# A change to a kernel

A Trainium2 kernel in Tile. Each change is traced through the code before it is run; then its result is given, and at the end why.

## The inputs

From the reference program:

~~~python
D_MODEL = 1024
BATCH = 1
SEQ = 512
DEPTH = 1
GRID_W = 64
CTX_LEN = 256
MLA_HEADS = 8
QK_NOPE = 64
QK_ROPE = 32
QK_HEAD = QK_NOPE + QK_ROPE
V_HEAD = 64
Q_LORA = 256
KV_LORA = 128
AXIS_DIM = QK_ROPE // 2
ROPE_BASE = 10000.0
Q_BLOCK = 128
MLA_WIDTH = MLA_HEADS * V_HEAD
GMLP_GROUPS = 8
GMLP_GROUP_DIM = 64
GMLP_WIDTH = GMLP_GROUPS * GMLP_GROUP_DIM
CHUNK = 128
D_MIX = MLA_WIDTH + GMLP_WIDTH
KV_COLS = KV_LORA + QK_ROPE
Q_START = KV_COLS
U_START = KV_COLS + Q_LORA
V_START = U_START + GMLP_WIDTH
IN_COLS = V_START + GMLP_WIDTH
D_FF = 2816
N_MOD = 9
EPS = 1e-6
kernel_name = "hymba_mla_gmlp_macaron_dit_layer"
_drawn_inputs = setup_inputs
def setup_inputs(seed: int = 0) -> dict:
    key = jax.random.key(seed)
    ks = jax.random.split(key, 26)
    f32 = jnp.float32
    def dense(k, shape, fan_in, gain=1.0):
        return jax.random.normal(k, shape, f32) * (gain * fan_in ** -0.5)
    def gain_vec(k, shape):
        return 1.0 + 0.02 * jax.random.normal(k, shape, f32)
    L = DEPTH
    return {
        "x": jax.random.normal(ks[0], (BATCH, SEQ, D_MODEL), f32),
        "c": jax.random.normal(ks[1], (BATCH, D_MODEL), f32),
        "ctx": jax.random.normal(ks[2], (BATCH, CTX_LEN, D_MODEL), f32),
        "c_ctx": jax.random.normal(ks[3], (D_MODEL,), f32),
        "w_ada": dense(ks[4], (L, D_MODEL, N_MOD * D_MODEL), D_MODEL, 0.5),
        "b_ada": 0.02 * jax.random.normal(ks[5], (L, N_MOD * D_MODEL), f32),
        "norm1_w": gain_vec(ks[6], (L, D_MODEL)),
        "ffn1_w1": dense(ks[7], (L, D_MODEL, D_FF), D_MODEL),
        "ffn1_w3": dense(ks[8], (L, D_MODEL, D_FF), D_MODEL),
        "ffn1_w2": dense(ks[9], (L, D_FF, D_MODEL), D_FF),
        "norm2_w": gain_vec(ks[10], (L, D_MODEL)),
        "w_in": dense(ks[11], (L, D_MODEL, IN_COLS), D_MODEL),
        "q_a_norm_w": gain_vec(ks[12], (L, Q_LORA)),
        "w_uq": dense(ks[13], (L, Q_LORA, MLA_HEADS * QK_HEAD), Q_LORA),
        "kv_a_norm_w": gain_vec(ks[14], (L, KV_LORA)),
        "w_ukv": dense(ks[15], (L, KV_LORA, MLA_HEADS * (QK_NOPE + V_HEAD)), KV_LORA),
        "q_norm_w": gain_vec(ks[16], (L, QK_HEAD)),
        "k_norm_w": gain_vec(ks[17], (L, QK_HEAD)),
        "v_norm_w": gain_vec(ks[18], (L, GMLP_GROUPS, GMLP_GROUP_DIM)),
        "w_s": dense(ks[19], (L, GMLP_GROUPS, CHUNK, CHUNK), CHUNK),
        "b_s": gain_vec(ks[20], (L, GMLP_GROUPS, CHUNK)),
        "w_out": dense(ks[21], (L, D_MIX, D_MODEL), D_MIX),
        "norm3_w": gain_vec(ks[22], (L, D_MODEL)),
        "ffn2_w1": dense(ks[23], (L, D_MODEL, D_FF), D_MODEL),
        "ffn2_w3": dense(ks[24], (L, D_MODEL, D_FF), D_MODEL),
        "ffn2_w2": dense(ks[25], (L, D_FF, D_MODEL), D_FF),
    }
def setup_inputs(seed=0):
    import zlib
    import numpy as np
    out = dict(_drawn_inputs(seed))
    spreads = {}
    factors = {'ctx': 8.0,
     'c_ctx': 2.791,
     'b_ada': 2.837,
     'norm1_w': 8.0,
     'norm2_w': 8.0,
     'q_a_norm_w': 30.691,
     'w_uq': 2.962,
     'kv_a_norm_w': 35.809,
     'q_norm_w': 26.722,
     'k_norm_w': 30.375,
     'v_norm_w': 34.678,
     'b_s': 34.398,
     'norm3_w': 37.916}
    for name, (base, spread) in spreads.items():
        noise = np.random.default_rng([zlib.crc32(name.encode()), seed]).standard_normal(out[name].shape)
        drawn = base * np.exp(spread * noise) if base else spread * noise
        out[name] = __import__('jax').numpy.asarray(drawn.astype(out[name].dtype))
    for name, factor in factors.items():
        out[name] = (out[name] * factor).astype(out[name].dtype)
    return out
~~~

## The kernel

This version passes the check below. Parts that the changes do not touch are left out, as marked.

~~~python
from contextlib import ExitStack
import concourse.bass as bass
import concourse.tile as tile
from concourse import mybir
from concourse.masks import make_identity
# ... lines 6 to 11 stand in the diff
PSUM = bass.MemoryType.PSUM
P = 128
D = 1024
NK = D // P
FF = 2816
NF = FF // P
HEADS = 8
NOPE = 64
ROPE = 32
# ... lines 21 to 28 stand in the diff
NCOLS = 105
def bc(ap, shape):
    return ap.to_broadcast(shape)
class Halves:
    def __init__(self, tiles):
        self.tiles = tiles
# ... lines 35 to 37 left out
class Stream:
    def __init__(self, nc, raw_pool, op_pool, op_bufs, dram):
        self.nc, self.raw_pool, self.op_pool, self.op_bufs, self.dram = nc, raw_pool, op_pool, op_bufs, dram
        self.cur = (-1, None)
    def raw(self, src, i):
        t = self.raw_pool.tile([P, 2048], F32, tag="raw", name=f"raw_{self.nc.next_id()}")
        self.nc.sync.dma_start(t, src[i])
        return t
    def split(self, dst, src, eng=None):
        self.nc.scalar.copy(dst[0], src)
        (eng or self.nc.vector).tensor_sub(dst[1], src, dst[0].bitcast(F32))
        return dst
    def operand(self, src, eng=None, shape=None):
        o = [self.op_pool.tile([P, 512], F32R, tag=f"op{p}", bufs=self.op_bufs, name=f"op{p}_{self.nc.next_id()}") for p in "hl"]
        self.split(o if shape is None else [t.rearrange(shape[0], **shape[1]) for t in o], src, eng)
        return o
# ... lines 54 to 63 stand in the diff
def mm3(nc, out, lhs, rhs, first, last, more=False):
    lh, ll = lhs
    rh, rl = rhs
    nc.tensor.matmul(out, lh, rh, start=first, stop=False, skip_group_check=more)
    nc.tensor.matmul(out, lh, rl, start=False, stop=False, skip_group_check=more)
    nc.tensor.matmul(out, ll, rh, start=False, stop=last, skip_group_check=more)
@with_exitstack
def layer_kernel(ctx: ExitStack, tc: tile.TileContext, xT, cvec, wfirst, wst, wada, wuq, wkpe, cols, wrope, bs, rope, out):
    nc = tc.nc
# ... lines 73 to 81 stand in the diff
    def mm():
        return ps.tile([P, 512], F32, tag="mm", bufs=4, name=f"mm_{nc.next_id()}")
    def bigs(n):
        return [t[:, i, :] for t in [big() for _ in range(n // 2)] for i in range(2)]
# ... lines 86 to 103 left out
    lat = lambda t, k: two(t[:, k, :])[:, :, 0:256]
    cxt = lambda t, k: two(t[:, k, :])[:, :, 256:384]
    parts = ((lat, 512, 0), (cxt, 256, 1))
    def seg_of(g):
        return ((g * 384, 256, 0), (g * 384 + 256, 128, 1))
    hctx = ExitStack()
    with right():
# ... lines 111 to 126 stand in the diff
        nc.sync.dma_start(x[:, k : k + 2, :], xT[:, k : k + 2, :])
    warm = mm()
    for i in range(6):
        nc.tensor.matmul(two(warm[:, :256]), ones, ones2, start=True, stop=True)
    for i in range(4):
        pt = mm()
        nc.tensor.matmul(pt, ones[0:1, :], crow[:, i * 512 : i * 512 + 512], start=True, stop=True)
        nc.scalar.activation(cb[:, i // 2, (i % 2) * 512 : (i % 2) * 512 + 512], pt, AF.Silu)
    nc.vector.tensor_scalar_add(b1, col[:, COL_B : COL_B + 72], 1.0)
    def ada_dot(raw, half, c, which, pool_side=False):
        if pool_side:
            pj = sp.tile([P, D], F32, tag="pjunk", bufs=2, name=f"pjunk_{nc.next_id()}")
# ... lines 139 to 145 stand in the diff
        )
    kinds = [("s", 0), ("a", 0), ("g", 0), ("s", 1), ("a", 1), ("g", 1), ("s", 2), ("a", 2), ("g", 2)]
    def mod_final(j, cs, which):
        kind, i = kinds[j]
        sl = slice(j * NK + cs.start, j * NK + cs.stop)
        a_ = acc[which][:, sl]
        if kind == "s":
            nc.vector.tensor_add(mod_s[i][which][:, cs], a_, col[:, sl])
        elif kind == "a":
            t = fp.tile([P, NK], F32, tag="mt", name=f"mt_{nc.next_id()}")
            nw = (COL_N1, COL_N2, COL_N3)[i]
            nc.vector.tensor_add(t[:, cs], a_, b1[:, sl])
            nc.vector.tensor_mul(mod_a[i][which][:, cs], t[:, cs], col[:, nw + cs.start : nw + cs.stop])
        else:
            nc.vector.tensor_add(mod_g[i][which][:, cs], a_, col[:, sl])
            if i != 1:
                nc.vector.tensor_scalar_mul(mod_g[i][which][:, cs], mod_g[i][which][:, cs], 0.5)
    def ada_raw(i):
        r = st.raw(wada, i)
# ... lines 165 to 169 left out
        for which in range(2 if items[0][0] < 5 else 1):
            for j, d, half in items:
                ada_dot(r, half, j * NK + d, which, i < 8 and which == 1)
            if i < 8:
                for j, d, half in items:
                    mod_final(j, slice(d, d + 1), which)
            elif (i - 8) % 4 == 3:
                mod_final(items[0][0], slice(0, NK), which)
    def rstd_of(pool, ssq, n, bufs=2):
        t = lambda s, b: pool.tile([P, n], F32, tag=f"{s}{n}", bufs=b, name=f"{s}_{nc.next_id()}")
        v, r0, r = t("rv", 1), t("ri", 1), t("rstd", bufs)
        nc.scalar.activation(r0, ssq, AF.Abs_reciprocal_sqrt, bias=epsc, scale=1.0 / D)
        nc.scalar.activation(v, ssq, AF.Identity, bias=epsc, scale=1.0 / D)
# ... lines 183 to 186 left out
    def make_h(pool, k, r, segs, i, oh, ol, o0):
        n = sum(s[1] for s in segs)
        x0 = segs[0][0]
        xr = pool.tile([P, n], F32, tag="xr", name=f"xr_{nc.next_id()}")
        hf = pool.tile([P, n], F32, tag="hf", name=f"hf_{nc.next_id()}")
        nc.gpsimd.tensor_mul(xr[:, :n], x[:, k, x0 : x0 + n], r[:, :n])
        for s0, sn, which in segs:
            nc.scalar.activation(
                hf[:, s0 - x0 : s0 - x0 + sn], xr[:, s0 - x0 : s0 - x0 + sn], AF.Identity,
                bias=mod_s[i][which][:, k : k + 1], scale=mod_a[i][which][:, k : k + 1],
            )
# ... lines 198 to 205 stand in the diff
        nc.scalar.copy(gh, v)
        nc.vector.tensor_sub(gl, v, gh.bitcast(F32))
    def evac_x(pt, dt, segs, i):
# ... lines 209 to 214 left out
    def evac_lat(pt, dt, i):
        nc.vector.scalar_tensor_tensor(lat(x, dt), two(pt), mod_g[i][0][:, dt : dt + 1], lat(x, dt), ALU.mult, ALU.add)
    class SsqAcc:
        def __init__(self, pool, n):
            self.pool, self.n = pool, n
            self.acc = None
        def add(self, dt, x0):
            n = self.n
            first = self.acc is None
            sq = self.pool.tile([P, n], F32, tag="sqa" if first else "sq", name=f"sq_{nc.next_id()}")
            nc.scalar.activation(sq[:, :n], x[:, dt, x0 : x0 + n], AF.Square)
            if first:
                self.acc = sq
            else:
                nc.gpsimd.tensor_add(self.acc[:, :n], self.acc[:, :n], sq[:, :n])
        def done(self):
            pt = mm()
            tc.keep_in_program_order(nc.tensor.matmul(pt[:, : self.n], ones, self.acc[:, : self.n], start=True, stop=True))
            return rstd_of(self.pool, pt[:, : self.n], self.n)
    sacc = sp.tile([P, 768], F32, bufs=1, name="sacc")
    for k in range(NK):
        sq = sacc if k == 0 else sp.tile([P, 768], F32, tag="sqx", bufs=3, name=f"sq0_{k}")
# ... lines 237 to 239 left out
    pts = [mm(), mm()]
# ... lines 241 to 243 left out
    rs = [rstd_of(sp, pts[0], 512, 1)]
    pts1 = sp.tile([P, 256], F32, bufs=1, name="ssqx")
    nc.scalar.copy(pts1, pts[1][:, :256])
    def first_h(k, which):
        sel, n, _ = parts[which]
        xa = sp.tile([P, 512], F32, tag="sg", name=f"xa0_{which}_{k}")
# ... lines 250 to 252 left out
        nc.scalar.activation(sel(hh, k), v, AF.Identity, bias=s_)
        nc.vector.scalar_tensor_tensor(sel(hl, k), v, s_, sel(hh, k).bitcast(F32), ALU.add, ALU.subtract)
    pbs = bigs(4) + [mm() for _ in range(4)]
    for k in range(NK):
        ada_raw(k)
        rw = raws.tile([P, 2048], F32, tag="raw", name=f"raw0_{k}")[:, :1024]
        nc.sync.dma_start(rw, wfirst[k])
        uh, ul = st.halves(rw, nc.gpsimd if k < 2 else None)
        first_h(k, 0)
        if k == 1:
            rs.append(rstd_of(sp, pts1, 256, 1))
            nc.scalar.activation(epsc2, epsc, AF.Silu)
        for i, pb in enumerate(pbs):
            c = slice(i * P, i * P + P)
            mm3(nc, two(pb), (uh[:, c], ul[:, c]), (lat(hh, k), lat(hl, k)), k == 0, k == NK - 1)
    for k in range(NK):
        first_h(k, 1)
    sctx.close()
# ... lines 271 to 277 stand in the diff
            return two(t)[:, :, 0:256]
        if g == "ctx":
            return two(t)[:, :, 256:384]
        return t[:, g : g + n]
    def up_units(f, u0):
        return [st.unit(u0 + 2 * f + w) for w in range(2)]
    def up1(f, us, pool, h, groups, only=None, part=None):
        gh, gl = gt[f] if f in gt else g_tile(f, pool)
        pbs, banks = part or ({}, bigs(2 * len(groups)))
        for w in range(2) if only is None else (only,):
            uh, ul = us[w] if isinstance(us, list) else st.unit(us + 2 * f + w)
            for g, n in groups:
                pb = banks.pop(0)
                pbs[g, w] = pb
                o = two(pb[:, :n]) if isinstance(g, str) else pb[:, :n]
                for k in range(NK):
                    s = slice(k * P, k * P + P)
# ... lines 295 to 336 stand in the diff
    kp_raw = rr[:, 512:768].rearrange("p (k e) -> p k e", k=NK)
    nc.sync.dma_start(ropet, rope)
    nc.sync.dma_start(kp_raw, wkpe)
    nc.sync.dma_start(rr[:, 384:448], wrope.partition_broadcast(P))
    nc.vector.tensor_copy(kpw[:, :, 0:ROPE], kp_raw)
    nc.vector.tensor_sub(kpw[:, :, ROPE:], kp_raw, kpw[:, :, 0:ROPE].bitcast(F32))
    nc.vector.tensor_add(i2, ident[0:64, 0:32], ident[0:64, 32:64])
# ... lines 344 to 347 left out
    for w in range(2):
        nc.vector.tensor_mul(cosw[:, w], ropet[:, :, 0:ROPE], bc(wr[:, w : w + 1, :], [P, 6, ROPE]))
        for h in range(2):
            for a in range(2):
                nc.vector.tensor_mul(
# ... lines 353 to 372 stand in the diff
        uh, ul = unit
        for k in range(NK):
            s = slice(k * P, k * P + P)
            mm3(nc, pt[:, :n], (uh[:, s], ul[:, s]), (hh[:, k, g : g + n], hl[:, k, g : g + n]),
                k == 0, k == NK - 1)
    def in_mm(g, part, t):
        g0 = g * 384
        if part == 0:
            t.append(mm())
            proj(t[0], uck, g0, 384)
        elif part == 1:
            t.append(bigs(2))
            for F in range(2):
                proj(t[1][F], uq[F], g0, 256)
        else:
            t.append(mm())
            for k in range(NK):
                nc.tensor.matmul(t[2][0:64, :384], kpw[:, k, :], hh[:, k, g0 : g0 + 384], start=k == 0, stop=False)
                nc.tensor.matmul(t[2][0:64, :384], kpw[:, k, :], hl[:, k, g0 : g0 + 384], start=False, stop=k == NK - 1)
    inA, inB = [], []
    in_mm(0, 0, inA)
    rB = sB.done()
# ... lines 395 to 401 stand in the diff
    qn = qpool.tile([P, 4, HEADS, QH], F32, name="qn")
    mixh = qpool.tile([P, 4, 512], F32R, name="mixh")
    mixl = qpool.tile([P, 4, 512], F32R, name="mixl")
    p2ctx = ExitStack()
    p2 = p2ctx.enter_context(tc.tile_pool(name="p2", bufs=1))
# ... lines 407 to 409 left out
    kpe = p2.tile([P, 6, ROPE], F32, name="kpe")
    kr = p2.tile([P, 6, ROPE], F32, name="kr")
# ... lines 412 to 416 left out
    p1ctx = ExitStack()
    with right():
        p1 = p1ctx.enter_context(tc.tile_pool(name="p1", bufs=2))
    p1actx = ExitStack()
    with right():
        p1a = p1actx.enter_context(tc.tile_pool(name="p1a", bufs=1))
# ... lines 423 to 427 left out
    def in_evac(g, pk, pq, pe):
        g0 = g * 384
        c = slice(g0, g0 + 384)
# ... lines 431 to 433 left out
        sqk = p1.tile([P, 384], F32, tag="t3", name=f"sqk{g}")
        nc.scalar.activation(sqk, pk[:, :384], AF.Square)
        c = slice(g * 256, g * 256 + 256)
        sq2 = p1.tile([P, 2, 256], F32, tag="t3", name=f"sqq{g}")
# ... lines 438 to 454 left out
    def projL(pt, unit):
        uh, ul = unit
# ... lines 457 to 460 left out
        pt = mm()
# ... lines 462 to 471 left out
    wq_raw = raws.tile([P, 2048], F32, tag="raw", name="wq_raw")[:, :1536]
# ... lines 473 to 492 left out
    def q_tile(t):
        pb = big()
# ... lines 495 to 518 left out
    kb = p1.tile([P, 6, ROPE], F32, tag="tb", bufs=1, name="kb")
    nc.gpsimd.tensor_tensor(rk, vk, nhalf[:, :6], ALU.pow)
    nc.vector.tensor_mul(sv, vk, rk)
    rope_apply(nc.gpsimd, kr, kpe, 1, slice(0, 6), ka, kb, None)
    nc.vector.tensor_mul(ka, kpe, kpe)
    nc.vector.tensor_reduce(sske, ka, axis=AX.X, op=ALU.add)
    nc.vector.tensor_scalar(sske, sske, QH * EPS, 1.0 / QH, ALU.add, ALU.mult)
    nc.vector.tensor_mul(sske, sske, vk)
    def v_norm(j, gv):
        pt = mm()
        for t in range(4):
            nc.tensor.transpose(pt[:, t * P : t * P + P], gv[:, t * P : t * P + P], ident)
        sq = p1.tile([P, 512], F32, tag="t3", name=f"sqg{j}")
        nc.scalar.activation(sq, pt, AF.Square)
        m8 = p1.tile([P, 8], F32, tag="m8", name=f"m8g{j}")
        nc.vector.tensor_reduce(m8, sq.rearrange("p (h d) -> p h d", d=64), axis=AX.X, op=ALU.add)
        nc.vector.tensor_scalar(m8, m8, 1.0 / 64, EPS, ALU.mult, ALU.add)
        nc.gpsimd.tensor_tensor(m8, m8, nhalf, ALU.pow)
        vn = p1.tile([P, 512], F32, tag="gv", name=f"vn{j}")
        nc.vector.tensor_mul(vn.rearrange("p (h d) -> p h d", d=64), pt.rearrange("p (h d) -> p h d", d=64),
                             bc(m8.unsqueeze(2), [P, 8, 64]))
        nc.scalar.copy(mixh[:, j, :], vn)
        nc.vector.tensor_sub(mixl[:, j, :], vn, mixh[:, j, :].bitcast(F32))
    p1actx.close()
    p3ctx = ExitStack()
    p3 = p3ctx.enter_context(tc.tile_pool(name="p3", bufs=2))
# ... lines 545 to 548 left out
    for j in range(4):
        pt = mm()
        projL(pt, st.unit(U_IN + 7 + j))
        gv = p1.tile([P, 512], F32, tag="gv", name=f"gv{j}")
        nc.scalar.activation(gv, pt, AF.Gelu_apprx_tanh)
        if prev:
            v_norm(*prev)
        prev = (j, gv)
    wkv = st.unit(U_KV, p3, "wkv")
# ... lines 558 to 563 stand in the diff
        kp = kctx.enter_context(tc.tile_pool(name="kpool", bufs=1))
    kn = kp.tile([P, 6, HEADS, QH], F32, name="kn")
    vv = kp.tile([P, 6, HEADS, P], F32R, name="vv")
    def k_tile(t):
        pb = big()
        s = slice(t * P, t * P + P)
        for n in range(2):
            m = slice(n * 512, n * 512 + 512)
            mm3(nc, pb[:, n, :], (ckvh[:, s], ckvl[:, s]), (wkv[0][:, m], wkv[1][:, m]), True, True)
        sq = p3.tile([P, 512], F32, tag="sqk", name=f"sqkt{t}")
        nc.scalar.activation(sq, pb[:, 0, :], AF.Square)
        m8 = p3.tile([P, HEADS], F32, tag="m8", name=f"m8k{t}")
        nc.vector.tensor_reduce(m8, sq.rearrange("p (h d) -> p h d", d=NOPE), axis=AX.X, op=ALU.add)
# ... lines 577 to 580 left out
        nc.vector.tensor_mul(kn[:, t, :, 0:NOPE], pb[:, 0, :].rearrange("p (h d) -> p h d", d=NOPE),
                             bc(m8.unsqueeze(2), [P, HEADS, NOPE]))
        nc.gpsimd.tensor_mul(kn[:, t, :, NOPE:], bc(kr[:, t : t + 1, :], [P, HEADS, ROPE]),
                             bc(n8.unsqueeze(2), [P, HEADS, ROPE]))
        r = rk[:, t : t + 1]
        v = pb[:, 1, :].rearrange("p (h d) -> p h d", d=64)
        nc.scalar.activation(vv[:, t, :, 0:64], v, AF.Copy, scale=r)
        nc.vector.scalar_tensor_tensor(vv[:, t, :, 64:P], v, r, vv[:, t, :, 0:64].bitcast(F32), ALU.mult, ALU.subtract)
    def gmlp_pair(j, p):
        pt = mm()
        s = slice(j * 256, j * 256 + 256)
        for t in range(2):
            m = slice((2 * p + t) * P, (2 * p + t) * P + P)
            mm3(nc, pt[:, t * 256 : t * 256 + 256], (mixh[:, j, m], mixl[:, j, m]), (wsu[0][:, s], wsu[1][:, s]), True, True)
        sg = p3.tile([P, 2, P], F32, tag="sg", name=f"sg{j}{p}")
        for h in range(2):
            r = slice(64 * h, 64 * h + 64)
            nc.vector.scalar_tensor_tensor(
                sg[r], pt.rearrange("p (b c) -> p b c", b=2)[r, :, h * P : h * P + P], col[r, COL_VW + j : COL_VW + j + 1],
                bc(bst[r, j : j + 1, :], [64, 2, P]), ALU.mult, ALU.add)
        c = slice(p * 256, p * 256 + 256)
        sf = sg.rearrange("p a b -> p (a b)")
# ... lines 603 to 614 left out
    def qk_head(h):
# ... lines 616 to 619 left out
        pt = mm()
# ... lines 621 to 625 left out
        for a in range(2):
            pb = mm()
# ... lines 628 to 633 left out
    def scores(h, t, tiles):
        qth, qtl, kth, ktl = tiles
        pb = big()
# ... lines 637 to 648 left out
    def probs_t(pe, pth, ptl, c0):
        c = slice(c0, c0 + P)
        for a in range(2):
# ... lines 652 to 654 left out
            src = pq[:, :384].rearrange("p (k c) -> p k c", c=P)
# ... lines 656 to 665 left out
        pt = mm()
# ... lines 667 to 678 left out
    def out_mm(pt, unit, dd, c, n):
        uh, ul = unit
# ... lines 681 to 692 left out
    for q in range(4):
        unit = st.unit(U_OG + q)
        for dd in range(2):
            pt = mm()
            out_mm(pt, unit, dd, slice(0, 512), 512)
            evac_lat(pt, q * 2 + dd, 1)
# ... lines 699 to 716 left out
    kctx.close()
    hactx = ExitStack()
    with right():
        hap = hactx.enter_context(tc.tile_pool(name="hap", bufs=1))
    def block(pool, name):
        return tuple(pool.tile([P, 4, 256], F32R, bufs=1, name=f"{name}{p}") for p in "hl")
    B11, B21 = block(hap, "b11"), block(hap, "b21")
    t3ctx = ExitStack()
# ... lines 725 to 733 stand in the diff
        nc.scalar.activation(hf[:, k, :], xr, AF.Identity, bias=mod_s[2][0][:, k : k + 1], scale=mod_a[2][0][:, k : k + 1])
        split([d[:, k % 4, :] for d in dst[k // 4]], hf[:, k, :])
    def out_group(g, sa, qs):
        for q in qs:
            unit = st.unit(U_OA + q)
            for dd in range(2):
                dt = q * 2 + dd
                pt = mm()
                out_mm(pt, unit, dd, slice(g * 256, g * 256 + 256), 256)
                evac_x(pt, dt, seg_of(g)[:1], 1)
                sa.add(dt, g * 384)
    sA, sB = SsqAcc(t3, 256), SsqAcc(t3, 256)
    out_group(0, sA, range(4))
    out_group(1, sB, range(2))
    rA = sA.done()
    for k in range(NK):
        h3_block(k, 0, rA, hfA, (B11, B21))
    out_group(1, sB, range(2, 4))
    ictx.close()
    qpool_ctx.close()
    hbctx = ExitStack()
    hbp = hbctx.enter_context(tc.tile_pool(name="hbp", bufs=1))
    B22 = block(hbp, "b22")
    T1, T2, T3, T4 = (block(hbp, f"t{i}") for i in range(1, 5))
    f2ctx = ExitStack()
    f2 = f2ctx.enter_context(tc.tile_pool(name="ffn2", bufs=2))
    gt.clear()
    def g2_tile(f):
        gt[f] = tuple(f2.tile([P, 512], F32R, tag=t, bufs=6, name=f"{t}_{nc.next_id()}") for t in ("gh", "gl"))
        return gt[f]
    t4ctx = ExitStack()
    t4 = t4ctx.enter_context(tc.tile_pool(name="t4", bufs=2))
    hfB = t4.tile([P, NK, 256], F32, bufs=1, name="hfB")
    B12 = block(t4, "b12")
    B = ((B11, B21), (B12, B22))
    def plain_mm(pb, unit, g):
        for k in range(NK):
            s = slice(k * P, k * P + P)
            blk = B[g][k // 4]
            mm3(nc, pb[:, :256], (unit[0][:, s], unit[1][:, s]), (blk[0][:, k % 4, :], blk[1][:, k % 4, :]), k == 0, k == NK - 1)
    def plain_evac(f, g, pb):
        gh, gl = gt[f]
        c = slice(g * 256, g * 256 + 256)
        evac_g(f2, pb, 256, gh[:, c], gl[:, c])
    g2_tile(0)
    us = up_units(0, U_UP2)
    pbA, pbB = bigs(2), bigs(2)
    plain_mm(pbA[0], us[0], 0)
    rB = sB.done()
    plain_mm(pbA[1], us[1], 0)
    plain_evac(0, 0, pbA)
    for k in range(NK):
        h3_block(k, 1, rB, hfB, (B12, B22))
# ... lines 787 to 794 stand in the diff
            unit = st.unit(U_UP2 + 2 * f + w)
            for g in range(2):
                plain_mm(pbs[g][w], unit, g)
        for g in range(2):
            plain_evac(f, g, pbs[g])
    for i in range(4):
# ... lines 801 to 803 left out
        nc.gpsimd.tensor_sub(hB2, hB2, hA1)
        nc.gpsimd.tensor_sub(hA2, hA2, hB2)
        for t, T in ((hA1, T1), (hB2, T2), (hB1, T3), (hA2, T4)):
# ... lines 807 to 871 stand in the diff
def kernel(**inputs):
    import numpy as np
    import concourse.bacc as bacc
# ... lines 875 to 877 left out
    W = {k: (v if k in ("x", "c", "ctx", "c_ctx") else v[0]) for k, v in a.items()}
    x, cx = W["x"][0], W["ctx"][0]
    seq = np.concatenate([x[:256], cx[:128], x[256:], cx[128:]], 0)
    xT = np.ascontiguousarray(seq.T.reshape(NK, P, 768).transpose(1, 0, 2))
    cvec = np.concatenate([W["c"][0], W["c_ctx"]])
    def tiles(w):
        k, m = w.shape
        return w.reshape(k // P, P, m // P, P).transpose(2, 1, 0, 3)
    def up_units(w1, w3):
        t = np.stack([tiles(w1), tiles(w3)], 1)
# ... lines 888 to 897 stand in the diff
        return np.concatenate(us, 0)
    wfirst = np.ascontiguousarray(us_first(up_units(W["ffn1_w1"][:, :512], W["ffn1_w3"][:, :512])))
    w_in = W["w_in"]
    wi = [w_in[:, 0:128], w_in[:, 160:288], w_in[:, 288:416]]
    wi += [w_in[:, 416 + 128 * j : 544 + 128 * j] for j in range(8)]
    wi = np.stack([w.reshape(NK, P, P).transpose(1, 0, 2).reshape(P, 1024) for w in wi])
    wkv = W["w_ukv"].reshape(P, HEADS, 2, 64).transpose(0, 2, 1, 3).reshape(1, P, 1024)
    ws = W["w_s"].transpose(2, 0, 1).reshape(1, P, 1024)
    def out_units(w):
# ... lines 907 to 915 stand in the diff
    first = t[:2].transpose(1, 2, 0, 3).reshape(NK, P, 2048)
    rest = t[2:].reshape(28, 2, P, D).transpose(0, 2, 1, 3).reshape(28, P, 2048)
    wada = np.ascontiguousarray(np.concatenate([first, rest], 0))
    wuq = np.ascontiguousarray(W["w_uq"].reshape(2, P, 768).transpose(1, 0, 2).reshape(P, 1536))
    wkpe = np.ascontiguousarray(w_in[:, 128:160].reshape(NK, P, ROPE).transpose(1, 0, 2))
    cl = lambda v: v.reshape(-1, P).T
    one64 = np.ones(64, f32)
    cols = np.concatenate([cl(W["b_ada"]), cl(W["norm1_w"]), cl(W["norm2_w"]), cl(W["norm3_w"]),
                           cl(W["q_a_norm_w"]), cl(W["kv_a_norm_w"]), cl(W["v_norm_w"]),
                           cl(np.concatenate([W["q_norm_w"][:64], one64])),
                           cl(np.concatenate([W["k_norm_w"][:64], one64]))], 1)
    cols = np.ascontiguousarray(cols)
    wrope = np.concatenate([W["q_norm_w"][64:], W["k_norm_w"][64:]])
    bs = np.ascontiguousarray(W["b_s"].reshape(4, 2, P).transpose(1, 0, 2).reshape(2, 512))
# ... lines 930 to 940 left out
    for name, arr in (("xT", xT), ("cvec", cvec), ("wfirst", wfirst), ("wst", wst), ("wada", wada), ("wuq", wuq), ("wkpe", wkpe),
# ... lines 942 to 949 left out
    return np.ascontiguousarray(o.transpose(2, 1, 0).reshape(512, D))[None]
~~~

## The check

Each version is built for the chip and then run in the instruction-level simulator with its race detector on. The run must end, and the outputs must be finite and agree with the reference within bounds. A version can fail by a data race, a semaphore race, a deadlock, NaN or inf, wrong values, a read of memory that it has not written, or a refusal by the build. The simulator fills memory that was never written with NaN and refuses most reads of bytes that still belong to an earlier tile. Tile gives a tile its slot at its first write; tiles of one tag take their slots in the order in which the code first writes them, while other ready work may be reordered; a deadlock over slots is found when the kernel is built.

## Change 1, to the kernel above

~~~diff
--- before.py
+++ after.py
@@ -6,6 +6,7 @@
 from concourse._compat import with_exitstack
 F32 = mybir.dt.float32
 F32R = mybir.dt.float32r
+BF16 = mybir.dt.bfloat16
 AF = mybir.ActivationFunctionType
 ALU = mybir.AluOpType
 AX = mybir.AxisListType
@@ -21,8 +22,13 @@
 QH = 96
 EPS = 1e-6
 SCALE = QH ** -0.5
-CHUNKS = [4, 4, 4, 4, 2, 4]
+CHUNKS1 = [4, 3, 3, 3, 3, 3, 3]
+CHUNKS2 = [4, 4, 4, 4, 2, 4]
 NFIRST = 4
+NPLAIN1 = 6
+NPLAIN2 = 2
+RAWS = 2
+OPS = 5
 GA, GB = (0, 384), (384, 384)
 COL_B, COL_N1, COL_N2, COL_N3 = 0, 72, 80, 88
 COL_QA, COL_KVA, COL_VW, COL_QN, COL_KN = 96, 98, 99, 103, 104
@@ -54,10 +60,14 @@
     def halves(self, src, eng=None):
         o = [self.operand(src[:, i * 512 : i * 512 + 512], eng) for i in range(2)]
         return Halves([t[0] for t in o]), Halves([t[1] for t in o])
-    def unit(self, u, pool=None, tag=None):
-        if self.cur[0] != u // 2:
-            self.cur = (u // 2, self.raw(self.dram, u // 2))
-        src = self.cur[1][:, (u % 2) * 1024 : (u % 2) * 1024 + 1024]
+    def unit(self, u, pool=None, tag=None, of=None):
+        if of and (u % 2 == 0 and u + 1 not in of or u % 2 and u - 1 not in of):
+            src = self.raw_pool.tile([P, 2048], F32, tag="raw", name=f"raw_{self.nc.next_id()}")[:, :1024]
+            self.nc.sync.dma_start(src, self.dram[u // 2][:, (u % 2) * 1024 : (u % 2) * 1024 + 1024])
+        else:
+            if self.cur[0] != u // 2:
+                self.cur = (u // 2, self.raw(self.dram, u // 2))
+            src = self.cur[1][:, (u % 2) * 1024 : (u % 2) * 1024 + 1024]
         if pool is None:
             return self.halves(src)
         return self.split([pool.tile([P, 1024], F32R, bufs=1, name=f"{tag}{p}") for p in "hl"], src)
@@ -73,9 +83,9 @@
     left = lambda: tc.using_default_side("left")
     right = lambda: tc.using_default_side("right")
     const = ctx.enter_context(tc.tile_pool(name="const", bufs=1))
-    raws = ctx.enter_context(tc.tile_pool(name="raws", bufs=3))
+    raws = ctx.enter_context(tc.tile_pool(name="raws", bufs=RAWS))
     opp = ctx.enter_context(tc.tile_pool(name="ops", bufs=1))
-    st = Stream(nc, raws, opp, 6, wst)
+    st = Stream(nc, raws, opp, OPS, wst)
     ps = ctx.enter_context(tc.tile_pool(name="ps", bufs=1, space=PSUM))
     def big():
         return ps.tile([P, 2, 512], F32, tag="big", bufs=2, name=f"big_{nc.next_id()}")
@@ -111,16 +121,12 @@
         hpool = hctx.enter_context(tc.tile_pool(name="hpool", bufs=1))
     hh = hpool.tile([P, NK, 768], F32R, name="hh")
     hl = hpool.tile([P, NK, 768], F32R, name="hl")
-    kpw = hpool.tile([P, NK, 64], F32R, name="kpw")
-    cosw = hpool.tile([P, 2, 6, ROPE], F32, name="cosw")
-    sinw = hpool.tile([P, 2, 6, ROPE], F32, name="sinw")
-    i2 = hpool.tile([64, ROPE], F32, name="i2")
     fctx = ExitStack()
     fp = fctx.enter_context(tc.tile_pool(name="ffn1", bufs=2))
     cb = fp.tile([P, 2, D], F32, bufs=1, name="cb")
-    crow = fp.tile([1, 2 * D], F32, tag="junk", bufs=1, name="crow")
     sctx = ExitStack()
     sp = sctx.enter_context(tc.tile_pool(name="start", bufs=2))
+    crow = sp.tile([1, 2 * D], F32, tag="sqx", bufs=3, name="crow")
     nc.scalar.dma_start(crow, cvec)
     nc.scalar.dma_start(col, cols)
     for k in range(0, NK, 2):
@@ -139,7 +145,7 @@
             nc.gpsimd.tensor_mul(pj, raw[:, half * D : half * D + D], cb[:, which, :])
             nc.scalar.activation(pj, pj, AF.Copy, accum_out=acc[which][:, c : c + 1])
             return
-        junk = fp.tile([P, D], F32, tag="junk", bufs=1, name=f"junk_{nc.next_id()}")
+        junk = fp.tile([P, D], BF16, tag="junk", bufs=1, name=f"junk_{nc.next_id()}")
         nc.vector.scalar_tensor_tensor(
             junk, raw[:, half * D : half * D + D], 1.0, cb[:, which, :], ALU.mult, ALU.mult,
             accum_out=acc[which][:, c : c + 1],
@@ -198,8 +204,8 @@
         o = slice(o0, o0 + n)
         nc.vector.tensor_copy(oh[:, k, o], hf[:, :n])
         nc.vector.tensor_sub(ol[:, k, o], hf[:, :n], oh[:, k, o].bitcast(F32))
-    def evac_g(pool, pb, n, gh, gl):
-        sg = pool.tile([P, 512], F32, tag="sg", name=f"sg_{nc.next_id()}")
+    def evac_g(pool, pb, n, gh, gl, tag="sg", bufs=2):
+        sg = pool.tile([P, n], F32, tag=tag, bufs=bufs, name=f"sg_{nc.next_id()}")
         nc.scalar.activation(sg[:, :n], pb[0][:, :n], AF.Silu)
         nc.vector.tensor_mul(sg[:, :n], pb[1][:, :n], sg[:, :n])
         v = two(sg[:, :n]) if len(gh.shape) == 3 else sg[:, :n]
@@ -271,7 +277,7 @@
     gp = fctx.enter_context(tc.tile_pool(name="ffn1g", bufs=2))
     gt = {}
     def g_tile(f, pool):
-        gt[f] = tuple(pool.tile([P, 768], F32R, tag=t, bufs=6, name=f"{t}_{nc.next_id()}") for t in ("gh", "gl"))
+        gt[f] = tuple(pool.tile([P, 768], F32R, tag=t, bufs=5, name=f"{t}_{nc.next_id()}") for t in ("gh", "gl"))
         return gt[f]
     def span(t, g, n):
         if g == "lat":
@@ -295,42 +301,153 @@
                     mm3(nc, o, (uh[:, s], ul[:, s]), (span(h[0][:, k, :], g, n), span(h[1][:, k, :], g, n)),
                         k == 0, k == NK - 1)
                 if w == 1:
-                    evac_g(pool, (pbs[g, 0], pb), n, span(gh, g, n), span(gl, g, n))
+                    evac_g(pool, (pbs[g, 0], pb), n, span(gh, g, n), span(gl, g, n), *(("sg", 1), ("p1", 2))[g == 0])
         return pbs, banks
-    def down(f0, n, u0, groups, evac, qs=None):
-        per = 8 // n
-        for q in qs or range(8 // per):
-            uh, ul = st.unit(u0 + q)
-            for dd in range(per):
-                dt = q * per + dd
-                for g, gn in groups:
-                    pt = mm()
-                    for fi in range(n):
-                        s = slice((dd * n + fi) * P, (dd * n + fi) * P + P)
-                        gh, gl = gt[f0 + fi]
-                        mm3(nc, pt[:, :gn], (uh[:, s], ul[:, s]),
-                            (gh[:, g : g + gn], gl[:, g : g + gn]), fi == 0, fi == n - 1)
-                    evac(pt, dt, g, gn)
-    starts = [sum(CHUNKS[:i]) for i in range(len(CHUNKS))]
+    def down(f0, n, u0, groups, evac, dts=range(NK), cache=None):
+        us = {} if cache is None else cache
+        for dt in dts:
+            for g, gn in groups:
+                pt = mm()
+                for fi in range(n):
+                    q, o = divmod(dt * n + fi, 8)
+                    if q not in us:
+                        us[q] = st.unit(u0 + q, of=range(u0, u0 + n))
+                    s = slice(o * P, o * P + P)
+                    gh, gl = gt[f0 + fi]
+                    mm3(nc, pt[:, :gn], (us[q][0][:, s], us[q][1][:, s]),
+                        (gh[:, g : g + gn], gl[:, g : g + gn]), fi == 0, fi == n - 1)
+                evac(pt, dt, g, gn)
+    starts1 = [sum(CHUNKS1[:i]) for i in range(len(CHUNKS1))]
+    starts2 = [sum(CHUNKS2[:i]) for i in range(len(CHUNKS2))]
     U_UP1, U_DN1, U_IN = 0, 44, 66
     U_KV, U_WS, U_OG, U_OA = U_IN + 11, U_IN + 12, U_IN + 13, U_IN + 17
     U_UP2 = U_IN + 22
     U_DN2 = U_UP2 + 44
     for f in range(NFIRST):
         gh, gl = g_tile(f, gp)
-        evac_g(gp, pbs[2 * f : 2 * f + 2], 512, span(gh, "lat", 512), span(gl, "lat", 512))
+        evac_g(gp, pbs[2 * f : 2 * f + 2], 512, span(gh, "lat", 512), span(gl, "lat", 512), ("sg", "c2")[f % 2], 1)
+    def split(dst, src):
+        nc.scalar.copy(dst[0], src)
+        nc.vector.tensor_sub(dst[1], src, dst[0].bitcast(F32))
+    def prod(pb, A, Bk, n, first=True):
+        for i in range(4):
+            s = slice(i * P, i * P + P)
+            mm3(nc, pb[:, :n], (A[0][:, s], A[1][:, s]), (Bk[0][:, i, :], Bk[1][:, i, :]), first and i == 0, i == 3, not first)
+    class Winograd:
+        def __init__(self, pool, n, u0, blocks, g_tile, sg_bufs):
+            self.sg_bufs = sg_bufs
+            self.pool, self.n, self.u0, self.blocks, self.g_tile = pool, n, u0, blocks, g_tile
+        def tmp(self, name, n, bufs=1):
+            return self.pool.tile([P, n], F32, tag=name, bufs=bufs, name=f"{name}_{nc.next_id()}")
+        def head(self, f):
+            n = self.n
+            r = st.raw(wst, (self.u0 + 2 * f) // 2)
+            q = [r[:, i * 512 : i * 512 + 512] for i in range(4)]
+            s1 = self.tmp("s1", 512)
+            nc.gpsimd.tensor_add(s1, q[2], q[3])
+            a11 = st.operand(q[0])
+            banks = [mm() for _ in range(4)] if f % 2 else bigs(4)
+            prod(banks[0], a11, self.blocks["B11"], n)
+            p1 = self.tmp("p1", n, 2)
+            nc.scalar.copy(p1, banks[0][:, :n])
+            return q, s1, banks, p1
+        def mid(self, hd):
+            n, bl = self.n, self.blocks
+            q, s1, (X, Y, Z, W), p1 = hd
+            prod(Z, st.operand(s1), bl["T1"], n)
+            prod(X, st.operand(q[1]), bl["B21"], n, False)
+            nc.gpsimd.tensor_sub(q[2], q[0], q[2])
+            nc.gpsimd.tensor_sub(q[0], s1, q[0])
+            nc.gpsimd.tensor_sub(q[1], q[1], q[0])
+            sl, c2 = self.tmp("sg", 2 * n, self.sg_bufs), self.tmp("c2", 2 * n, 1)
+            nc.scalar.activation(sl[:, 0:n], X[:, :n], AF.Silu)
+            prod(Y, st.operand(q[0]), bl["T2"], n)
+            u2, u3 = self.tmp("u2", n), self.tmp("u3", n)
+            nc.vector.tensor_add(u2, Y[:, :n], p1)
+            prod(W, st.operand(q[2]), bl["T3"], n)
+            nc.vector.tensor_add(u3, W[:, :n], u2)
+            nc.vector.tensor_add(c2[:, n:], Z[:, :n], u3)
+            return u2, sl, c2
+        def tail(self, f, hd, md):
+            n, bl = self.n, self.blocks
+            q, s1, (X, Y, Z, W), p1 = hd
+            u2, sl, c2 = md
+            prod(W, st.operand(q[3]), bl["T4"], n, False)
+            nc.vector.tensor_add(c2[:, 0:n], W[:, :n], u2)
+            prod(Z, st.operand(q[1]), bl["B22"], n, False)
+            nc.vector.tensor_add(sl[:, n:], Z[:, :n], u2)
+            nc.scalar.activation(sl[:, n:], sl[:, n:], AF.Silu)
+            nc.gpsimd.tensor_mul(c2, c2, sl)
+            split(self.g_tile(f), c2)
+        def run(self, f0, after):
+            hd = self.head(f0)
+            for f in range(f0, NF):
+                md = self.mid(hd)
+                nxt = self.head(f + 1) if f + 1 < NF else None
+                self.tail(f, hd, md)
+                hd = nxt
+                after(f)
     ada_next = 8
-    for f in range(NF):
-        up1(f, U_UP1, gp, (hh, hl), [("ctx", 256)] if f < NFIRST else [GA, GB])
+    def after1(f):
+        nonlocal ada_next
         if f >= NFIRST:
             for _ in range(2 if f < 6 or f % 2 else 1):
                 if ada_next < 36:
                     ada_raw(ada_next)
                     ada_next += 1
-        for ci, n in enumerate(CHUNKS[:-1]):
-            if f == starts[ci] + n + (1 if ci == 0 else 0):
-                down(starts[ci], n, U_DN1 + starts[ci], [GA, GB],
+        for ci, n in enumerate(CHUNKS1[:-1]):
+            if f == starts1[ci] + n + (1 if ci == 0 else 0):
+                down(starts1[ci], n, U_DN1 + starts1[ci], [GA, GB],
                      lambda pt, dt, g, gn: evac_x(pt, dt, seg_of(g // 384), 0))
+    t1ctx = ExitStack()
+    for f in range(NPLAIN1):
+        up1(f, U_UP1, gp, (hh, hl), [("ctx", 256)] if f < NFIRST else [GA, GB])
+        if f == NFIRST - 1:
+            with right():
+                t1 = t1ctx.enter_context(tc.tile_pool(name="t1", bufs=1))
+            hb = lambda k0, g0: tuple(t[:, k0 : k0 + 4, g0 : g0 + 384] for t in (hh, hl))
+            blocks = {"B11": hb(0, 0), "B21": hb(4, 0), "B22": hb(4, 384), "T1": hb(0, 384)}
+            for j in range(2, 5):
+                blocks[f"T{j}"] = tuple(t1.tile([P, 4, 384], F32R, name=f"u{j}{p}") for p in "hl")
+            B12 = blocks["T1"]
+            f32 = lambda b, p, i: b[p][:, i, :].bitcast(F32)
+            for i in range(4):
+                t = [gp.tile([P, 384], F32, tag=tag, bufs=b, name=f"tt{tag}{i}") for tag, b in (("p1", 2), ("p1", 2), ("u2", 1))]
+                if i == 0:
+                    c2 = gp.tile([P, 768], F32, tag="c2", bufs=1, name="ttc2")
+                    tmps = [c2[:, 0:384], c2[:, 384:768]]
+                    tmps += [gp.tile([P, n], F32, tag=tag, bufs=1, name=f"tt{tag}")[:, :384] for tag, n in (("s1", 512), ("u3", 384))]
+                B11, B21, B22 = (blocks[b] for b in ("B11", "B21", "B22"))
+                d = t[2]
+                def diff(dst, a, b):
+                    nc.gpsimd.tensor_sub(dst, f32(a, 0, i), f32(b, 0, i))
+                    nc.gpsimd.tensor_sub(d, f32(a, 1, i), f32(b, 1, i))
+                    nc.gpsimd.tensor_add(dst, dst, d)
+                def less(dst, a, b):
+                    nc.gpsimd.tensor_sub(dst, f32(a, 0, i), b)
+                    nc.gpsimd.tensor_add(dst, dst, f32(a, 1, i))
+                diff(t[0], B22, B12)
+                split([b[:, i, :] for b in blocks["T3"]], t[0])
+                diff(tmps[i], B12, B11)
+                less(t[1], B22, tmps[i])
+                split([b[:, i, :] for b in blocks["T2"]], t[1])
+                less(t[2], B21, t[1])
+                split([b[:, i, :] for b in blocks["T4"]], t[2])
+        after1(f)
+    for i in range(4):
+        split([b[:, i, :] for b in blocks["T1"]], tmps[i])
+    Winograd(gp, 384, U_UP1, blocks, lambda f: g_tile(f, gp), 1).run(NPLAIN1, after1)
+    t1ctx.close()
+    cctx = ExitStack()
+    with right():
+        cp = cctx.enter_context(tc.tile_pool(name="cpool", bufs=1))
+    kpw = cp.tile([P, NK, 64], F32R, name="kpw")
+    cosw = cp.tile([P, 2, 6, ROPE], F32, name="cosw")
+    sinw = cp.tile([P, 2, 6, ROPE], F32, name="sinw")
+    i2 = cp.tile([64, ROPE], F32, name="i2")
+    nctx = ExitStack()
+    with right():
+        npool = nctx.enter_context(tc.tile_pool(name="npool", bufs=2))
     rr = raws.tile([P, 2048], F32, tag="raw", name="ropraw")
     ropet = rr[:, 0:384].rearrange("p (t e) -> p t e", t=6)
     wr = rr[:, 384:448].rearrange("p (w e) -> p w e", w=2)
@@ -353,20 +470,21 @@
                     v5(sinw[:, w])[:, :, a, h, :], v5(ropet[:, :, ROPE:])[:, :, a, h, :],
                     bc(wv[:, w : w + 1, a, 1 - h, :], [P, 6, 8]),
                 )
-    def last_down(g, sa, qs):
+    caches = {}, {}
+    def last_down(g, sa, dts):
         def ev(pt, dt, g0, gn):
             evac_x(pt, dt, seg_of(g0 // 384), 0)
             sa.add(dt, g0)
-        down(starts[-1], CHUNKS[-1], U_DN1 + starts[-1], [(GA, GB)[g]], ev, qs)
-    sA, sB = SsqAcc(gp, 384), SsqAcc(gp, 384)
-    last_down(0, sA, range(4))
+        down(starts1[-1], CHUNKS1[-1], U_DN1 + starts1[-1], [(GA, GB)[g]], ev, dts, caches[g])
+    sA, sB = SsqAcc(npool, 384), SsqAcc(npool, 384)
+    last_down(0, sA, range(8))
     def normA():
         rA = sA.done()
         for k in range(NK):
-            make_h(gp, k, rA, seg_of(0), 1, hh, hl, 0)
-    last_down(1, sB, range(1))
+            make_h(npool, k, rA, seg_of(0), 1, hh, hl, 0)
+    last_down(1, sB, range(2))
     normA()
-    last_down(1, sB, range(1, 4))
+    last_down(1, sB, range(2, 8))
     uck = st.unit(U_IN)
     uq = [st.unit(U_IN + 1), st.unit(U_IN + 2)]
     def proj(pt, unit, g, n):
@@ -395,7 +513,8 @@
     in_mm(0, 1, inA)
     in_mm(0, 2, inA)
     for k in range(NK):
-        make_h(gp, k, rB, seg_of(1), 1, hh, hl, 384)
+        make_h(npool, k, rB, seg_of(1), 1, hh, hl, 384)
+    nctx.close()
     fctx.close()
     qpool_ctx = ExitStack()
     qpool = qpool_ctx.enter_context(tc.tile_pool(name="qpool", bufs=1))
@@ -558,6 +677,7 @@
     wsu = st.unit(U_WS, p3, "wsu")
     v_norm(*prev)
     p1ctx.close()
+    cctx.close()
     hctx.close()
     kctx = ExitStack()
     with right():
@@ -725,9 +845,6 @@
     with right():
         t3 = t3ctx.enter_context(tc.tile_pool(name="t3", bufs=2))
     hfA = t3.tile([P, NK, 256], F32, bufs=1, name="hfA")
-    def split(dst, src):
-        nc.scalar.copy(dst[0], src)
-        nc.vector.tensor_sub(dst[1], src, dst[0].bitcast(F32))
     def h3_block(k, g, r, hf, dst):
         xr = t3.tile([P, 256], F32, tag="xr", name=f"xr_{nc.next_id()}")
         nc.gpsimd.tensor_mul(xr, x[:, k, g * 384 : g * 384 + 256], r)
@@ -787,8 +904,7 @@
     for w in range(2):
         plain_mm(pbB[w], us[w], 1)
     plain_evac(0, 1, pbB)
-    NPLAIN = 2
-    for f in range(1, NPLAIN):
+    for f in range(1, NPLAIN2):
         g2_tile(f)
         pbs = bigs(2), bigs(2)
         for w in range(2):
@@ -807,65 +923,16 @@
             split([d[:, i, :] for d in T], t)
     t4ctx.close()
     t3ctx.close()
-    def prod(pb, A, Bk, first=True):
-        for i in range(4):
-            s = slice(i * P, i * P + P)
-            mm3(nc, pb[:, :256], (A[0][:, s], A[1][:, s]), (Bk[0][:, i, :], Bk[1][:, i, :]), first and i == 0, i == 3, not first)
-    def tmp(name, n=256, bufs=2):
-        return f2.tile([P, n], F32, tag=name, bufs=bufs, name=f"{name}_{nc.next_id()}")
-    def sw_head(f):
-        r = st.raw(wst, (U_UP2 + 2 * f) // 2)
-        q = [r[:, i * 512 : i * 512 + 512] for i in range(4)]
-        s1 = tmp("s1", 512)
-        nc.gpsimd.tensor_add(s1, q[2], q[3])
-        a11 = st.operand(q[0])
-        banks = [mm() for _ in range(4)] if f % 2 else bigs(4)
-        prod(banks[0], a11, B11)
-        p1 = tmp("p1")
-        nc.scalar.copy(p1, banks[0][:, :256])
-        return r, q, s1, banks, p1
-    def sw_mid(f, st_):
-        r, q, s1, (X, Y, Z, W), p1 = st_
-        prod(Z, st.operand(s1), T1)
-        prod(X, st.operand(q[1]), B21, False)
-        nc.gpsimd.tensor_sub(q[2], q[0], q[2])
-        nc.gpsimd.tensor_sub(q[0], s1, q[0])
-        nc.gpsimd.tensor_sub(q[1], q[1], q[0])
-        sl = tmp("sg", 512)
-        c2 = tmp("c2", 512)
-        nc.scalar.activation(sl[:, 0:256], X[:, :256], AF.Silu)
-        prod(Y, st.operand(q[0]), T2)
-        u2 = tmp("u2")
-        nc.vector.tensor_add(u2, Y[:, :256], p1)
-        prod(W, st.operand(q[2]), T3)
-        u3 = tmp("u3")
-        nc.vector.tensor_add(u3, W[:, :256], u2)
-        nc.vector.tensor_add(c2[:, 256:512], Z[:, :256], u3)
-        return u2, sl, c2
-    def sw_tail(f, st_, mid):
-        r, q, s1, (X, Y, Z, W), p1 = st_
-        u2, sl, c2 = mid
-        prod(W, st.operand(q[3]), T4, False)
-        nc.vector.tensor_add(c2[:, 0:256], W[:, :256], u2)
-        prod(Z, st.operand(q[1]), B22, False)
-        nc.vector.tensor_add(sl[:, 256:512], Z[:, :256], u2)
-        nc.scalar.activation(sl[:, 256:512], sl[:, 256:512], AF.Silu)
-        nc.gpsimd.tensor_mul(c2, c2, sl)
-        gh, gl = g2_tile(f)
-        split((gh, gl), c2)
     def ev3(pt, dt, g, gn):
         evac_lat(pt, dt, 2)
         nc.sync.dma_start(two(out[:, dt, :]), lat(x, dt))
-    head = sw_head(NPLAIN)
-    for f in range(NPLAIN, NF):
-        mid = sw_mid(f, head)
-        nxt = sw_head(f + 1) if f + 1 < NF else None
-        sw_tail(f, head, mid)
-        head = nxt
-        for ci, n in enumerate(CHUNKS[:-1]):
-            if f == starts[ci] + n:
-                down(starts[ci], n, U_DN2 + starts[ci], [(0, 512)], lambda pt, dt, g, gn: evac_lat(pt, dt, 2))
-    down(starts[-1], CHUNKS[-1], U_DN2 + starts[-1], [(0, 512)], ev3)
+    def after2(f):
+        for ci, n in enumerate(CHUNKS2[:-1]):
+            if f == starts2[ci] + n:
+                down(starts2[ci], n, U_DN2 + starts2[ci], [(0, 512)], lambda pt, dt, g, gn: evac_lat(pt, dt, 2))
+    blocks = {"B11": B11, "B21": B21, "B22": B22, "T1": T1, "T2": T2, "T3": T3, "T4": T4}
+    Winograd(f2, 256, U_UP2, blocks, g2_tile, 2).run(NPLAIN2, after2)
+    down(starts2[-1], CHUNKS2[-1], U_DN2 + starts2[-1], [(0, 512)], ev3)
     f2ctx.close()
     hbctx.close()
     hactx.close()
@@ -888,10 +955,10 @@
         return t.reshape(-1, P, 1024)
     def us_first(u):
         return u.reshape(8, P, NK, P).transpose(2, 1, 0, 3).reshape(NK, P, 1024)
-    def down_units(w2):
+    def down_units(w2, chunks):
         us, f0 = [], 0
         t = w2.reshape(NF, P, NK, P)
-        for n in CHUNKS:
+        for n in chunks:
             b = t[f0 : f0 + n].transpose(1, 2, 0, 3).reshape(P, n, 1024)
             us.append(b.transpose(1, 0, 2))
             f0 += n
@@ -907,9 +974,9 @@
         t = w.reshape(4, P, NK, P).transpose(1, 2, 0, 3).reshape(P, 4, 1024)
         return t.transpose(1, 0, 2)
     pad = np.zeros((1, P, 1024), f32)
-    us = [up_units(W["ffn1_w1"], W["ffn1_w3"]), down_units(W["ffn1_w2"]), wi, wkv, ws,
+    us = [up_units(W["ffn1_w1"], W["ffn1_w3"]), down_units(W["ffn1_w2"], CHUNKS1), wi, wkv, ws,
           out_units(W["w_out"][512:]), out_units(W["w_out"][:512]), pad,
-          up_units(W["ffn2_w1"], W["ffn2_w3"]), down_units(W["ffn2_w2"])]
+          up_units(W["ffn2_w1"], W["ffn2_w3"]), down_units(W["ffn2_w2"], CHUNKS2)]
     wst = np.concatenate(us, 0)
     wst = np.ascontiguousarray(wst.reshape(-1, 2, P, 1024).transpose(0, 2, 1, 3)).reshape(-1, P, 2048)
     t = W["w_ada"].reshape(D, 9, NK, P).transpose(1, 2, 3, 0)
~~~

### Trace

1. Hunks in order.
- Constants: `BF16`, `CHUNKS1`/`CHUNKS2`, `NPLAIN1=6`, `NPLAIN2=2`, `RAWS` 3→2, `OPS` 6→5.
- `unit(..., of=)`: half-tile load into tag `raw`.
- `kpw`, `cosw`, `sinw`, `i2` leave `hpool`; `crow` moves to `sp` tag `sqx`; `junk` becomes bf16.
- `evac_g`: tag and bufs arguments. `g_tile`: 6→5 slots.
- `down`: flat index, cache. New `split`, `prod`, `Winograd`, `after1`; pools `t1`, `cpool`, `npool`.
- `last_down` by `dt`; `make_h` in `npool`; two closes added.
- FFN2: old `sw_*` replaced by the class.
- Host: `down_units(w2, chunks)`.

2. Host layout against `divmod(dt * n + fi, 8)`. `t[...].transpose(1, 2, 0, 3)` is (P, dt, fi, 128), so block `dt*n+fi` lies in unit `/8`, column block `%8`. With n=3, dt=2, fi=2 the index is 8: unit 1, block 0. Last: 7*3+2=23: unit 2, block 7. `CHUNKS1` sums to 22, so `U_IN` stays 66.

3. Pairing under `of`. Chunk starts are 0,4,7,10,13,16,19. The chunk at 4 has units 48–50: 48/49 share a raw, 50 loads alone. The chunk at 7 has 51 (alone), 52/53. The last has 63 (alone), 64/65. Does `cur` go stale? `last_down(0)` leaves `cur=(32, raw)`; `last_down(1)` loads 63 again, then unit 64 finds `cur[0]==32` and reads the earlier tile, which stays live because that later read is one of its accessors. Live raws: pair 32 and 63, two slots. Pair 33 for U_IN takes the slot of 63. This closes.

4. Two raw slots in `run`. `head(f+1)` loads while `tail(f)` still reads raw f: two live. `after(f)` then uses the slot of f for each `ada_raw` and down raw in turn, and `head(f+2)` comes after `mid(f+1)`. Every wait is on earlier work. `ropraw` is last read, in the printed lines, when `cosw`/`sinw` are built; pair 34 (68/69) plus `wq_raw` also make two.

5. `gh`/`gl` at five slots. Chunk 0 goes down at `f == 0 + 4 + 1`, f=5, after `up1(5)`, so gt[0..5] are six tiles. Does gt[5] block? Its first write is `nc.scalar.copy(gh, v)` in `evac_g`; it waits for gt[0], released by `down(0, 4, ...)`. That down reads gt[0..3], takes `mm` banks, raws and operands; `up1(5)` holds only the big banks, one `p1` and one `sg`, and its operands free when its matmuls end. Nothing in down reads gt[5], so it is ready work that can pass the waiting copy. Later downs (f=7: tiles 4..7) need four.

6. Operand slots. `uck` and the two `uq` units take two slots per tag each: six against five. The second half of `uq[1]` waits until some earlier half is released. `uck` is read in `in_mm(0, 0, inA)` and, the `inB` list implies, again for g=1. Must the second use follow `uq[1]`? The g=1 ckv product needs `hh[..., 384:768]` from `make_h` with `rB`, whose matmul is `sB.done()`; neither reads `uq[1]`. It writes an `mm` tile, whereas the blocked group writes a `big` tile. Between them `in_mm(0, 2)` takes an `mm` and is ready. So `in_mm(1, 0)` can run early and release `uck`. The order of the `in_mm(1, ...)` calls is left out; an `mm` tile in between whose first write needs `pq` would hold `in_mm(1, 0)` back. The printed lines show none.

7. Winograd algebra. q0=A11, q1=A12 (w1), q2=A21, q3=A22 (w3). Code: S1=q2+q3, q2←A11−A21, q0←S1−A11, q1←A12−S2. X=A11·B11+A12·B21. u2=P1+P6, u3=u2+P7, `c2[n:]`=u3+P5=C22. W gains A22·T4, so T4 must be B21−T2: `less(t[2], B21, t[1])` gives that. Z gains S4·B22, so `sl[n:]`=u2+P5+P3=C12. T1=B12−B11, T2=B22−T1, T3=B22−B12 all match `diff`/`less`. The result order [g0 | g1] of 384 columns each matches `g_tile`. Closed.

8. `T1` aliases B12 in `hh[:, 0:4, 384:768]`. Are plain reads of B12 still to come when it is overwritten? The T tiles are made at f=3 after `up1(3)`; `up1(4)`, `up1(5)` read B12, and only after that loop `split([... blocks["T1"]], tmps[i])` runs; Tile orders write after read. The four `tmps` live in `c2`, `s1`, `u3` across f=4,5, where `up1` uses only `p1` and `sg`. No slot conflict. All 768 columns of hh/hl were written by `first_h` for both parts.

9. PSUM in the class. For odd f the banks are four `mm` tiles, the whole tag. `after(f)` with even f, such as 10, calls down between `head(11)` and `mid(11)`. Only banks[0] has been first written then; Z, Y, W come after the down tiles in write order, so three slots serve down. Each product has its own 2 KiB bank; n=384 fits. `prod(..., False)` accumulates onto a bank whose first matmul used start, as the Trainium skill's PSUM page requires (the first matmul clears has_written, later ones add).

10. One-buffer temps: `c2`, `sg`, `u2`, `u3`, `s1` of f are last read by `tail(f)` or `mid(f)`, before the next write in program order. Bufs agree per tag: gp `sg` 1, `c2` 1, `p1` 2; f2 `sg` 2. `"ctx" == 0` is False, so ctx takes `sg`.

11. Engines. GpSimd operands `q`, `s1`, `f32(...)`, `c2`, `sl` are all SBUF; the PSUM page's ban on GpSimd is kept. bf16 `junk` is SBUF output only, never read; `acc` keeps its type, and the VectorE page gives fp32 internal compute, so the sum does not need the bf16 values.

12. Pool order. Right side: hpool, t1 (closed), cpool, npool (closed before p1 opens), p1, p1a; then p1, cctx, hctx close. Last-in first-out. `i2`, `cosw` outlive p1, closing where hpool does as formerly.

13. Space in FFN1, KiB: raws 16, ops 20, cb 8, junk 2, gh/gl 30, temps 14, x 24, hh/hl 48, t1 36: 198, plus constants of several KiB. The constants and any `evac_x` temporary are left out, so an exact sum against about 208 cannot be formed; no overflow shows. `sqx` grows to 3×8 KiB, but `sp` closes before gp and t1 open.

14. `ada_next`: f=4,5 give four, f=6..21 give 8+16=24, reaching 36. Item 11 finishes `mod_g[0]` at f=5 before the first down.

15. Weighing. The algebra, layout, lifetimes and banks close. The riskiest access is the sixth operand of `uq[1]` with five slots; it closes on `in_mm(1, 0)` needing only `uck` and `hh`, subject to hidden call order. A slot deadlock there ranks first among possible failures, space second. The forecast is a pass.

Verdict before the run: it passes the check (chance of passing: 66 in 100).

### Result

The version passed the check.

## Why change 1 passed

A near version deadlocked:

~~~text
DeadlockException: Deadlock detected!
Tile raw_2673_2674 (needed by I-2675, InstDMACopy from kernel.py::50) is waiting for a slot of tag 'raw' of pool 'raws' (bufs=2); all of that tag's slots are held by raw_2229_2230, raw_2498_2499.
If the tiles on a line above must be live at the same time, raise bufs= for their tag or give some of them another tag.
  line 1009, in kernel: with tile.TileContext(nc, schedule_with_timeline_sim=True) as tc:
~~~

From that version to this one:

~~~diff
--- before.py
+++ after.py
@@ -61,8 +61,12 @@
         o = [self.operand(src[:, i * 512 : i * 512 + 512], eng) for i in range(2)]
         return Halves([t[0] for t in o]), Halves([t[1] for t in o])
-    def unit(self, u, pool=None, tag=None):
-        if self.cur[0] != u // 2:
-            self.cur = (u // 2, self.raw(self.dram, u // 2))
-        src = self.cur[1][:, (u % 2) * 1024 : (u % 2) * 1024 + 1024]
+    def unit(self, u, pool=None, tag=None, of=None):
+        if of and (u % 2 == 0 and u + 1 not in of or u % 2 and u - 1 not in of):
+            src = self.raw_pool.tile([P, 2048], F32, tag="raw", name=f"raw_{self.nc.next_id()}")[:, :1024]
+            self.nc.sync.dma_start(src, self.dram[u // 2][:, (u % 2) * 1024 : (u % 2) * 1024 + 1024])
+        else:
+            if self.cur[0] != u // 2:
+                self.cur = (u // 2, self.raw(self.dram, u // 2))
+            src = self.cur[1][:, (u % 2) * 1024 : (u % 2) * 1024 + 1024]
         if pool is None:
             return self.halves(src)
@@ -308,5 +312,5 @@
                     q, o = divmod(dt * n + fi, 8)
                     if q not in us:
-                        us[q] = st.unit(u0 + q)
+                        us[q] = st.unit(u0 + q, of=range(u0, u0 + n))
                     s = slice(o * P, o * P + P)
                     gh, gl = gt[f0 + fi]
~~~

The tightest place is tag `raw` with `RAWS = 2`. In `run`, `head(f + 1)` loads its tile while `tail(f)` still reads `q[3]` and `q[1]` of the previous one, so the pipeline alone fills both slots. Seven mostly three-unit chunks break the two-units-per-tile pairing: the chunk at 4 uses units 48 to 50, and unit 50 shares pair 25 with unit 51, which the chunk at 7 needs only at f=10.

In the near version `unit` kept that pair in `self.cur`, and `st.raw` in `head` does not change `self.cur`. The tile loaded at f=7 therefore stayed live until f=10. At `head(9)` it and f=8's tile likely hold both slots (raw_2498 and raw_2229 likely, as the message gives no roles). `head(9)` waits for `tail(8)` to release a slot. The operands of `tail(8)` come after `a11` of `head(9)` in their tags' write order, so neither proceeds. The message states the slot rule and names the DMA as the waiter.

`if of and (u % 2 == 0 and u + 1 not in of or u % 2 and u - 1 not in of):` loads such a unit alone, and `of=range(u0, u0 + n)` passes the chunk. Each `raw` tile of a down called from `after1` then ends within that down.

On a chip. No chip run of this version is shown, and a pass in the simulator leaves that open.

The trace in hindsight. Steps 3 and 4 decided it: 50 and 51 load alone, and two raws are live across `head(f+1)` and `tail(f)`. They did not say what a shared pair held across chunks would do, and step 15 named the operand slots of `uq[1]` as riskiest instead; the near run failed on `raw`.

Step 9 is false in "Each product has its own 2 KiB bank": seven products share four banks, two each in X, Z and W and one in Y. The accumulation it describes next is right.

Step 6 rested on the left-out order of the `in_mm(1, ...)` calls, and step 13 on unprinted constants. The result settles both for this build: no operand deadlock and no overflow. Step 5's reordering also held.

To carry over. When a change cuts a rotating tag's `bufs` and makes odd-sized groups over paired units, check whether a cached pair straddles two groups and stays live across a loop that already needs every slot.
